# A change to a kernel

A Trainium2 kernel in raw Bass. Each change is traced through the code before it is run; then its result is given, and at the end why.

## The inputs

From the reference program:

~~~python
D_MODEL = 1024
BATCH = 1
SEQ = 512
DEPTH = 2
DEC_BATCH = 1
DEC_SEQ = 256
PAST_LEN = 128
N_MEM = 256
EPS = 1e-6
S5_WIDTH = D_MODEL // 2
S5_GROUP = 16
S5_GROUPS = S5_WIDTH // S5_GROUP
S5_STATE = 64
GLA_HEADS = 4
GLA_DV = (D_MODEL // 2) // GLA_HEADS
GLA_DK = GLA_DV // 2
GLA_RANK = 16
GLA_TAU = 16.0
GLA_CHUNK = 64
GLA_QK = GLA_HEADS * GLA_DK
GLA_V = GLA_HEADS * GLA_DV
EV_COLS = S5_WIDTH + 2 * GLA_QK + 2 * GLA_V + 2 * GLA_RANK
EV_SPLITS = (S5_WIDTH, S5_WIDTH + GLA_QK, S5_WIDTH + 2 * GLA_QK,
             S5_WIDTH + 2 * GLA_QK + GLA_V, S5_WIDTH + 2 * GLA_QK + 2 * GLA_V)
DIFF_HEADS = 8
DIFF_DK = 64
DIFF_DV = 2 * DIFF_DK
Q_BLOCK = 128
X_HEADS = 4
X_DH = D_MODEL // X_HEADS
D_FF = 4 * D_MODEL
N_EVEN = (DEPTH + 1) // 2
N_ODD = DEPTH // 2
kernel_name = "hybrid_s5_gla_diffattn_encoder"
~~~

The reference program's inputs, by name, type and shape:

~~~text
x_prompt: float32 [1, 512, 1024]
x_sample: float32 [1, 256, 1024]
mem_prompt: float32 [1, 256, 1024]
mem_sample: float32 [1, 256, 1024]
norm_mix: float32 [2, 1024]
norm_cross: float32 [2, 1024]
norm_mem: float32 [2, 1024]
norm_mlp: float32 [2, 1024]
ev_w_in: float32 [1, 1024, 2080]
ev_w_out: float32 [1, 1024, 1024]
s5_lambda_re: float32 [1, 2, 32, 64]
s5_lambda_im: float32 [1, 2, 32, 64]
s5_log_step: float32 [1, 2, 32]
s5_b_re: float32 [1, 2, 32, 64, 16]
s5_b_im: float32 [1, 2, 32, 64, 16]
s5_c_re: float32 [1, 2, 32, 16, 64]
s5_c_im: float32 [1, 2, 32, 16, 64]
s5_d: float32 [1, 32, 16]
s5_w_glu: float32 [1, 512, 512]
gla_w_gate: float32 [1, 2, 16, 256]
gla_b_gate: float32 [1, 2, 256]
gla_norm: float32 [1, 128]
od_w_in: float32 [1, 1024, 3072]
od_w_out: float32 [1, 1024, 1024]
diff_q_norm: float32 [1, 64]
diff_k_norm: float32 [1, 64]
diff_lambda_q1: float32 [1, 64]
diff_lambda_k1: float32 [1, 64]
diff_lambda_q2: float32 [1, 64]
diff_lambda_k2: float32 [1, 64]
diff_norm: float32 [1, 128]
x_w_q: float32 [2, 1024, 1024]
x_w_kv: float32 [2, 1024, 2048]
x_w_o: float32 [2, 1024, 1024]
x_q_norm: float32 [2, 256]
x_k_norm: float32 [2, 256]
mlp_w1: float32 [2, 1024, 4096]
mlp_w2: float32 [2, 4096, 1024]
~~~

## The kernel

This version passes the check below. Parts that the changes do not touch are left out, as marked.

~~~python
import math
from collections import deque
from contextlib import ExitStack
from itertools import zip_longest
import numpy as np
import concourse.bass as bass
from concourse import mybir
F32 = mybir.dt.float32
F32R = mybir.dt.float32r
U8 = mybir.dt.uint8
ALU = mybir.AluOpType
ACT = mybir.ActivationFunctionType
AX = mybir.AxisListType
P = 128
D = 1024
KT = D // P
TP, TS = 512, 256
T = TP + TS
TT = T // P
M = 512
UC = 256
# ... lines 22 to 25 left out
FB = 4
EPS = 1e-6
G, NS, GC = 32, 64, 16
SC = 8
NCH = T // SC
GB = 8
# ... lines 32 to 37 left out
XH = 4
# ... lines 39 to 48 left out
    at, out = 0, {}
    for name, w in widths:
        out[name] = (at, w)
        at += w
    return out, at
# ... lines 54 to 64 stand in the diff
        self.base = 0
    def at(self, n):
        return self.base + n
    def take(self, n):
        self.base += n
        return self.base - n
class Chain:
    def __init__(self, sig):
        self.sig = sig
        self.n = 0
        self.eng = None
        self.reg = None
    def start(self, eng):
        self.eng, self.n = eng, 0
# ... lines 79 to 92 left out
    def close(self):
        self.sig.base += self.n
        self.n = 0
def build(nc, params, x_in, mem_in, wstream, wt_in, wglr_in, wglu_in, wgate_in, bc_in, tab_in, u_dram, y_dram, k_dram, v_dram, out):
    ctx = ExitStack()
    with ctx:
        def sb(name, shape, dt=F32, on=ctx):
            return on.enter_context(nc.sbuf_tensor(name, shape, dt))
        def sig(name):
            return Signal(ctx, nc, name)
        par = sb("par", [P, NPAR])
        x = sb("x", [P, KT, T])
        gains = sb("gains", [P, 16])
# ... lines 106 to 108 left out
        sq = sb("sq", [P, 2, T], on=front)
        ps = ctx.enter_context(nc.psum_tensor("ps", [P, 8, 512], F32))
        def pcol(name, lo=0, n=None):
            a, w = COLS[name]
            return par[:, a + lo:a + lo + (w if n is None else n)]
        ident, ones, ones64 = pcol("ident"), pcol("ones"), pcol("ones64")
        def banks(b, n=T):
            return ps[:, b:b + 2, :].rearrange("p b n -> p (b n)")[:, 0:n]
        loaded = sig("loaded")
# ... lines 118 to 143 left out
        dma = {n: sig(n) for n in ("dma0", "dma1", "dma2", "dma3")}
# ... lines 145 to 148 left out
            def __init__(self, on, cols=T):
                serial[0] += 1
                n = serial[0]
                self.in_h = sb(f"in_h{n}", [P, KT, cols], F32R, on=on)
                self.in_l = sb(f"in_l{n}", [P, KT, cols], F32R, on=on)
                self.w_h = sb(f"w_h{n}", [P, SPL, KT, UC], F32R, on=on)
                self.w_l = sb(f"w_l{n}", [P, SPL, KT, UC], F32R, on=on)
# ... lines 156 to 179 left out
        def pe_product(pe, sp_, kind, g=0, rhs=None, ready=None, ready_at=0, cols=T, free_wait=None,
                       after=None):
# ... lines 182 to 225 left out
        def wait_tile(eng, n, g=0):
            eng.wait_ge(tile_done.sem, g * 8 + (tile_done.base + n + 1))
        def act_rsqrt(eng, dst, mean, square, src, scale, done=None):
# ... lines 229 to 238 left out
        def act_norm(eng, src, cols=T, loads=None, before_root=None, after_root=None):
# ... lines 240 to 251 left out
        def pe_norm(eng, cols=T):
# ... lines 253 to 259 left out
        def dve_norm(eng, src, gain, sp_, cols=T):
# ... lines 261 to 274 left out
        def act_norm_high(eng, sp_, cols=T):
# ... lines 276 to 278 left out
        def dve_split(eng, src, sp_, cols=T):
# ... lines 280 to 292 left out
        def head_norm_stage(items, mat, width, cols=T, extra=None):
# ... lines 294 to 352 left out
            def _(sp):
                sp.dma_start(par[:, :], params).then_inc(loaded.sem, 16)
                sp.dma_start(x[:, :, :], x_in.rearrange("(k p) t -> p k t", p=P)).then_inc(loaded.sem, 16)
                for s in range(RAW):
                    sp.dma_start(raw[:, s, :, :], wstream[s].rearrange("p (k n) -> p k n", k=KT))\
                        .then_inc(w_loaded[s].sem, 16)
                sp.wait_ge(loaded.sem, 32)
            @block.scalar
            def _(a):
                nc.scalar.preload_act_table_set("natural_log_exp_and_others")
# ... lines 363 to 376 left out
        def product_stage(src, kinds, evac, norm=None, cols=T, evac_engine="vector",
                          dve_pre=None, act_pre=None, dve_post=None, pe_post=None, heads=None, loads=None):
# ... lines 379 to 426 left out
                def _(sp):
                    if loads is not None:
                        loads[0](sp)
                    sp_weights(sp, n * UPP)
                @block.gpsimd
                def _(g):
                    pool_low(g, sp_, n * UPP)
# ... lines 434 to 495 left out
        def free(ins):
            return ins.then_inc(tile_free.sem, 1)
        def add_residual(v, g, i):
            free(nc.vector.tensor_tensor(x[:, i, :], banks(2 * (i % 2)), x[:, i, :], ALU.add))
        def s5_gla():
# ... lines 501 to 548 left out
                nc.scalar.activation(S["step"], pcol("lstep"), ACT.Exp).then_inc(pc_in.sem, 1)
# ... lines 550 to 601 left out
                def _(sp):
                    sp.dma_start(bin_[:, :, :, :], bc_in[0:2].rearrange("i p (g c) -> p i g c", c=GC)).then_inc(ld.sem, 16)
                    sp.dma_start(cc[:, :, :, :], bc_in[2:4].rearrange("i p (g c) -> p i g c", c=GC)).then_inc(ld.sem, 16)
                    sp.dma_start(wglr[:, :, :], wglr_in).then_inc(ld.sem, 16)
# ... lines 606 to 726 left out
                def _(a):
                    nc.scalar.activation(lr[:, :], banks(4)[0:32], ACT.Copy).then_inc(y_ready.sem, 1)
                    act_prep(a)
                @block.tensor
                def _(pe):
                    pe_prep(pe, 0, True)
                @block.gpsimd
                def _(g):
                    pool_chain.start(g)
                    pool_prep(0)
                    pool_chain.close()
# ... lines 738 to 785 left out
                    def _(g):
                        if more:
                            pool_chain.start(g)
                            pool_prep(b + 1)
                            pool_chain.close()
# ... lines 791 to 874 left out
                def _(sp):
                    sp.dma_start(b1[:, 0:4, :], y_dram.rearrange("(k p) s j -> p k (s j)", p=P)).then_inc(ld.sem, 16)
                    sp.dma_start(wglu[:, :, :], wglu_in).then_inc(ld.sem, 16)
# ... lines 878 to 890 left out
                def _(a):
                    for o in range(4):
                        a.wait_ge(vt_done.sem, vt_done.at(o + 1))
                        if o >= 2:
                            a.wait_ge(st_ready.sem, st_ready.at(o - 1))
                        nc.scalar.activation(et[:, o % 2, :], banks(2 * (o % 2)), ACT.Tanh, scale=0.5).then_inc(vt_ready.sem, 1)
# ... lines 897 to 940 left out
                def _(sp):
                    sp.dma_start(wg[:, :, :], wgate_in).then_inc(ld.sem, 16)
                    lo = TAB["masks"][0]
                    sp.dma_start(masks[:, :], tab_in[:, lo:lo + 2 * P]).then_inc(ld.sem, 16)
                    sp.wait_ge(ld.sem, ld.at(32))
                @block.scalar
                def _(a):
                    nc.scalar.preload_act_table_set("natural_log_exp_and_others")
# ... lines 949 to 1027 left out
                    def _(g):
                        for z in range(2):
                            g.wait_ge(d_out.sem, d_out.at(z + 1))
                            nc.gpsimd.tensor_tensor(qout[:, z, :], b1[:, 4 + t, :], gts[z][1], ALU.mult)
                            nc.gpsimd.tensor_tensor(qrel[:, z, :], b1[:, 4 + t, :], gts[z][2], ALU.mult)
# ... lines 1033 to 1096 left out
                    def _(a):
                        for hh in range(2):
                            a.wait_ge(oo_done.sem, oo_done.at(hh + 1))
                            nc.scalar.activation(act[:, 4 + 2 * t + hh, :], banks(4 + 2 * hh), ACT.Copy)
# ... lines 1101 to 1104 left out
                def _(a):
                    for h in range(GH):
                        nc.scalar.activation(gt[:, h, :], b2[:, 4 + h, :], ACT.Tanh, scale=0.5).then_inc(e_in.sem, 1)
                @block.vector
                def _(v):
                    dve_chain.start(v)
                    for h in range(GH):
                        v.wait_ge(e_in.sem, e_in.at(h + 1))
                        ts(gt[:, h, :], gt[:, h, :], 0.5, 0.5, ALU.mult, ALU.add)
                        tt(b2[:, 4 + h, :], b2[:, 4 + h, :], gt[:, h, :], ALU.mult)
                    dve_chain.close()
# ... lines 1116 to 1121 left out
                def _(a):
                    nc.scalar.preload_act_table_set("natural_log_exp_and_others")
                    for k in range(4):
                        nc.scalar.activation(b1[:, k, :], act[:, k, :], ACT.Copy)
            gl.close()
            head_norm_stage([([act[:, 4 + h, :]], [pcol("gnorm")], [b1[:, 4 + h, :]]) for h in range(GH)], ones, DV, extra=gate)
# ... lines 1128 to 1169 stand in the diff
            N = {"P": TP, "S": TS}
            BL = {"P": TP // P, "S": TS // P}
            GI = {"P": 0, "S": 1}
            fl = ExitStack()
# ... lines 1174 to 1178 left out
            in_h = {g: sb(f"in_h{g}", [P, KT, N[g]], F32R, on=fl) for g in "PS"}
            in_l = {g: sb(f"in_l{g}", [P, KT, N[g]], F32R, on=fl) for g in "PS"}
            hid_h, hid_l, R = {}, {}, {}
# ... lines 1182 to 1187 left out
            ring = {g: sb(f"ring{g}", [P, 2, N[g]], on=fl) for g in "PS"}
            acc = {g: sb(f"acc{g}", [P, N[g]], on=fl) for g in "PS"}
            y = {g: sb(f"y{g}", [P, N[g]], on=fl) for g in "PS"}
            rq = {g: sb(f"rq{g}", [P, XH * BL[g]], on=fl) for g in "PS"}
            at = sb("at", [P, 2, 512], on=fl)
# ... lines 1193 to 1195 left out
            def part(g, lo, k, n):
                return R[g][:, lo:lo + k * n].rearrange("p (k n) -> p k n", k=k)
            qx = {g: part(g, 0, KT, N[g]) for g in "PS"}
            km = {g: part(g, KT * N[g], KT, 256) for g in "PS"}
            vm = {g: part(g, KT * N[g] + 2048, 2, D) for g in "PS"}
# ... lines 1201 to 1206 stand in the diff
            wl = [sig(f"wl{i}") for i in range(NRAW)]
# ... lines 1208 to 1218 stand in the diff
                    z = gs[g]
                    self.root, self.new = z["sroot"].take(1) + 1, z["snew"].take(1) + 1
# ... lines 1221 to 1233 stand in the diff
                def __init__(self, g):
                    self.hx = gs[g]["hx"].take(KT)
                    self.m = {}
                def ready(self, k):
                    m = self.m[k]
                    return tf[m % 2].sem, m // 2 + 1
            class Cross:
                def __init__(self, g, layer):
                    self.g, self.layer = g, layer
                    self.halves = N[g] // 256
                    self.n = XH * self.halves
                    self.b = sc_done.take(self.n)
# ... lines 1246 to 1252 stand in the diff
                def __init__(self, g):
                    z = gs[g]
# ... lines 1255 to 1266 left out
                def ready(self, k):
                    return gs[self.g]["ar"].sem, self.ar + k + 1
                def item(self, c):
# ... lines 1270 to 1275 stand in the diff
                    self.kind, self.g, self.w0, self.ready, self.n = kind, g, w0, ready, n
                    self.rhs = (in_h[g], in_l[g]) if rhs is None else rhs
# ... lines 1278 to 1292 left out
            def later(*steps):
                queue.extend(steps)
            def tile(prod, i):
                prod.last = len(tiles)
                if prod.up is not None:
                    prod.up.m[i] = len(tiles)
                tiles.append((prod, i, len(tiles)))
                slots.append((tiles[-1], queue.popleft() if queue else []))
            def run(prod):
                for i in range(prod.n):
                    tile(prod, i)
            def drain():
                while queue:
                    slots.append((None, queue.popleft()))
            def norm_steps(nm, cuts):
                r = [[("nstat", nm), ("napply", nm, 0, cuts[0])]]
                for j, hi in enumerate(cuts):
                    r.append([("nfin", nm, cuts[j - 1] if j else 0, hi)])
                    if hi < KT:
                        r[-1].append(("napply", nm, hi, cuts[j + 1]))
                return r
            FINE, PAIRS = (1, 2, 3, 4, 6, 8), (2, 4, 6, 8)
            def cross_steps(a):
                return [[("cross", a, t)] for t in range(a.n + 2)]
            def diff_steps(d, qkv):
                return [[("diff", d, qkv, t)] for t in range(d.n + 4)]
            class Mlp:
                def __init__(self, g, layer, first, last):
                    self.order = []
                    for f in range(FB):
                        up = Up(g)
                        u = Product("up", g, WT[f"up{layer}{f}"], first.ready, up=up)
                        d = Product("res", g, WT[f"dn{layer}{f}"], up.ready, rhs=(hid_h[g], hid_l[g]), norm=last if f == FB - 1 else None)
                        self.order += [(p_, i) for p_ in (u, d) for i in range(KT)]
                def run(self, n):
# ... lines 1328 to 1356 stand in the diff
            mS.run(16)
            nP1 = Norm("P", "mix1")
# ... lines 1359 to 1371 left out
            nS = Norm("S", "cross1")
# ... lines 1373 to 1379 left out
            later([("qstat", q)], *cross_steps(a))
# ... lines 1381 to 1398 left out
            qp = Product("q", "P", WT["q1"], nP.ready)
            run(qp)
            ap_ = Cross("P", 1)
            ap_.stat, ap_.q_last = qp.stat, qp.last
            later([("qstat", qp)], *cross_steps(ap_))
            mS.run(11)
            drain()
            nP = Norm("P", "mlp1")
# ... lines 1407 to 1409 left out
            assert not mS.order
            mP = Mlp("P", 1, nP, None)
# ... lines 1412 to 1433 stand in the diff
                a.wait_ge(wl[n % NRAW].sem, 16 * (n // NRAW + 1))
                if n >= NHI:
                    a.wait_ge(td.sem, n - NHI + 1)
                nc.scalar.activation(whi[:, n % NHI, :, :], wraw[:, n % NRAW, :, :], ACT.Copy).then_inc(wh.sem, 1)
            def low(v, n):
                v.wait_ge(wh.sem, n + 1)
                nc.vector.tensor_tensor(wlo[:, n % NRAW, :, :], wraw[:, n % NRAW, :, :],
                                        whi[:, n % NHI, :, :].bitcast(F32), ALU.subtract).then_inc(wr.sem, 1)
# ... lines 1442 to 1448 stand in the diff
                pe.wait_ge(wr.sem, m + 1)
                if m >= 2:
                    pe.wait_ge(tf[m % 2].sem, m // 2)
# ... lines 1452 to 1459 left out
                last.then_inc(td.sem, 1)
            def pe_post(pe, t):
                prod, i, m = t
                g, z = prod.g, gs[prod.g]
# ... lines 1464 to 1479 stand in the diff
                    pe.wait_ge(tf[m % 2].sem, m // 2 + 1)
                    if i > 16:
                        pe.wait_ge(z["vcp"].sem, prod.vcp + i - 16)
                    for b in range(BL[g]):
                        last = nc.tensor.transpose(ps[:, 5, b * P:(b + 1) * P], ring[g][:, i % 2, b * P:(b + 1) * P], ident)
# ... lines 1485 to 1497 stand in the diff
                        pe.wait_ge(trc.sem, a.b)
                if t < a.n:
                    q_ = a.b + t
                    h, half = t // a.halves, t % a.halves
                    if q_ >= 2:
                        pe.wait_ge(expd.sem, q_ - 1)
                    for b in range(2):
                        for j in range(2):
                            lo = half * 256 + b * P
# ... lines 1507 to 1509 left out
            def pe_cross(pe, a, t):
# ... lines 1511 to 1520 left out
                    last.then_inc(tr.sem, 1)
                if 0 <= t - 2 < a.n:
# ... lines 1523 to 1528 stand in the diff
                    for j in range(2):
                        for kt in range(2):
# ... lines 1531 to 1550 left out
            def pe_diff(pe, a, qkv_, t):
# ... lines 1552 to 1561 left out
                if 0 <= t - 2 < a.n:
# ... lines 1563 to 1565 left out
                    if t == 2:
                        pe.wait_ge(z["vcp"].sem, qkv_.vcp + KT)
                    if b == 0 and h >= 2:
                        pe.wait_ge(z["an"].sem, a.an + h - 1)
                    for j in range(nk):
                        last = nc.tensor.matmul(ps[:, 6 + h % 2, b * P:(b + 1) * P], dv[g][:, j, h * P:(h + 1) * P],
                                                at[:, q_ % 2, j * P:(j + 1) * P], start=(j == 0), stop=(j == nk - 1))
# ... lines 1573 to 1579 stand in the diff
            def act_stat(a, s, ready=None):
                z = gs[s.g]
                a.wait_ge(*(ready or (z["ssum"].sem, s.sum)))
# ... lines 1583 to 1587 left out
            def act_square(a, nm, i, src):
                z = gs[nm.g]
                if i >= 2:
                    a.wait_ge(z["acd"].sem, nm.ac + max(1, i - 2))
                nc.scalar.activation(ring[nm.g][:, i % 2, :], src, ACT.Square).then_inc(z["sqd"].sem, 1)
            def act_tile(a, t):
                prod, i, m = t
                g, z, b = prod.g, gs[prod.g], m % 2
                acc_ps = ps[:, b, 0:N[g]]
                if prod.kind == "res":
# ... lines 1598 to 1603 stand in the diff
                        a.wait_ge(z["tqd"].sem, prod.tq + i // 2)
                    nc.scalar.activation(ring[g][:, i % 2, :], acc_ps, ACT.Square).then_inc(z["sqd"].sem, 1)
                    nc.scalar.activation(qx[g][:, i, :], acc_ps, ACT.Copy).then_inc(tf[b].sem, 1)
                elif prod.kind == "qkv":
                    a.wait_ge(td.sem, m + 1)
                    if 2 <= i < 18:
                        a.wait_ge(z["ssum"].sem, prod.stats[i - 2].sum)
                    if i >= 18:
                        a.wait_ge(z["vtr"].sem, prod.vtr + i - 17)
                    if i < 16:
                        nc.scalar.activation(ring[g][:, i % 2, :], acc_ps, ACT.Square).then_inc(z["sqd"].sem, 1)
# ... lines 1615 to 1618 left out
                elif prod.kind == "up":
                    a.wait_ge(td.sem, m + 1)
                    act_chain(nc.scalar.activation(acc_ps, acc_ps, ACT.Relu))
                    act_chain(nc.scalar.activation(acc_ps, acc_ps, ACT.Square))
                    nc.scalar.activation(hid_h[g][:, i, :], acc_ps, ACT.Copy).then_inc(z["hx"].sem, 1)
            def act_post(a, t):
# ... lines 1625 to 1632 stand in the diff
            def act_cross_exp(a, c_, t):
                g = c_.g
                if t == 1:
                    a.wait_ge(gs[g]["snew"].sem, c_.stat.new)
                if 0 <= t - 1 < c_.n:
                    q_ = c_.b + t - 1
                    h, half = (t - 1) // c_.halves, (t - 1) % c_.halves
# ... lines 1640 to 1674 left out
                    nc.scalar.activation(ring[g][:, 0, :], ps[:, 6 + h % 2, 0:N[g]], ACT.Square).then_inc(z["sqd"].sem, 1)
# ... lines 1676 to 1679 left out
                    a.wait_ge(z["an"].sem, d_.an + h + 1)
                    nc.scalar.activation(in_h[g][:, h, :], ring[g][:, 1, :], ACT.Copy).then_inc(z["ah"].sem, 1)
            def dve_stat(v, s):
                z, bank, to = gs[s.g], ps[:, 2, 0:s.n], s.to[:, 0:s.n]
                v.wait_ge(z["sroot"].sem, s.root)
                dve_chain(nc.vector.scalar_tensor_tensor(bank, bank, float(s.width * EPS), to, ALU.add, ALU.mult))
                dve_chain(nc.vector.scalar_tensor_tensor(bank, bank, -0.5 / s.width, to, ALU.mult, ALU.mult))
                nc.vector.scalar_tensor_tensor(to, bank, 1.5, to, ALU.add, ALU.mult).then_inc(z["snew"].sem, 1)
                v.wait_ge(z["snew"].sem, s.new)
# ... lines 1689 to 1692 left out
                v.wait_ge(z["sqd"].sem, nm.sq + i + 1)
                if i >= 2:
                    v.wait_ge(z["acd"].sem, nm.ac + i - 1)
                nc.vector.tensor_tensor(acc[g][:, :], ring[g][:, 0, :] if i == 1 else acc[g][:, :], ring[g][:, i % 2, :], ALU.add)\
                    .then_inc(z["acd"].sem, 1)
            def dve_tile(v, t):
                prod, i, m = t
                g, z, b = prod.g, gs[prod.g], m % 2
                if prod.kind == "res":
                    v.wait_ge(td.sem, m + 1)
                    nc.vector.tensor_tensor(x[:, i, cols(g)], ps[:, b, 0:N[g]], x[:, i, cols(g)], ALU.add).then_inc(tf[b].sem, 1)
                    if prod.norm is not None:
# ... lines 1705 to 1710 stand in the diff
                        .then_inc(tf[b].sem, 1)
# ... lines 1712 to 1717 stand in the diff
                if prod.kind == "qkv" and i < 16:
                    dve_stat(v, prod.stats[i])
                    dst = (dq, dk)[i // 8][g][:, i % 8, :]
                    gain = gains[:, 8 + i:9 + i] if i < 8 else pcol("dk")
                    nc.vector.scalar_tensor_tensor(dst, dst, gain, y[g][:, :], ALU.mult, ALU.mult).then_inc(z["ap"].sem, 1)
                if prod.kind == "qkv" and i >= 16:
                    v.wait_ge(z["vtr"].sem, prod.vtr + i - 15)
                    nc.vector.tensor_copy(dv[g][:, :, (i - 16) * P:(i - 15) * P], ps[:, 5, 0:N[g]].rearrange("p (b n) -> p b n", n=P))\
                        .then_inc(z["vcp"].sem, 1)
            def dve_apply(v, nm, lo, hi):
                g, z = nm.g, gs[nm.g]
# ... lines 1729 to 1735 stand in the diff
                for k in range(lo, hi):
                    v.wait_ge(z["ah"].sem, nm.ah + k + 1)
                    nc.vector.tensor_tensor(in_l[g][:, k, :], ring[g][:, k % 2, :], in_h[g][:, k, :].bitcast(F32), ALU.subtract)\
                        .then_inc(z["ar"].sem, 1)
            def dve_cross_prob(v, a, t):
                if 0 <= t - 1 < a.n:
                    q_ = a.b + t - 1
                    s_ = st[:, q_ % 2, :]
# ... lines 1744 to 1747 left out
            def dve_cross_max(v, a, t):
                g = a.g
                if t < a.n:
                    q_ = a.b + t
                    h, half = t // a.halves, t % a.halves
# ... lines 1753 to 1785 left out
                        .then_inc(z["an"].sem, 1)
# ... lines 1787 to 1810 left out
                        .then_inc(z["ar"].sem, 1)
            with nc.Block() as block:
# ... lines 1813 to 1825 stand in the diff
                            store(sp, m)
                    sp.wait_ge(stored.sem, 16 * 2 * KT)
# ... lines 1828 to 1852 left out
                def _(a):
# ... lines 1854 to 1859 left out
                    for t, steps in slots:
# ... lines 1861 to 1872 left out
                            act_post(a, before)
                        before = t
# ... lines 1875 to 1881 stand in the diff
                                act_stat(a, step[1].stat, (gs[step[1].g]["tqd"].sem, step[1].tq + XH))
                            elif step[0] == "cross":
# ... lines 1884 to 1891 left out
                def _(v):
# ... lines 1893 to 1929 left out
                                dve_diff_out(v, step[1], step[3])
# ... lines 1931 to 1938 stand in the diff
    import numpy as _np
# ... lines 1940 to 1943 left out
    def cols(v):
        return v.reshape(-1, P).T
# ... lines 1946 to 1949 left out
    for layer in range(DEPTH):
# ... lines 1951 to 1953 left out
    for name, src in (("dq", "diff_q_norm"), ("dk", "diff_k_norm")):
# ... lines 1955 to 1976 left out
    def units(a):
        n = a.shape[1] // UC
# ... lines 1979 to 1991 stand in the diff
            late[f"dn{layer}{fb}"] = w["mlp_w2"][layer][fb * 1024:(fb + 1) * 1024]
# ... lines 1993 to 2021 left out
~~~

## The check

Each version is built for the chip and then run in the instruction-level simulator with its race detector on. The run must end, and the outputs must be finite and agree with the reference within bounds. A version can fail by a data race, a semaphore race, a deadlock, NaN or inf, wrong values, a read of memory that it has not written, or a refusal by the build. The simulator fills memory that was never written with NaN and refuses most reads of bytes that still belong to an earlier tile.

## Change 1, to the kernel above

~~~diff
--- before.py
+++ after.py
@@ -54,11 +54,11 @@
 COLS, NPAR = _param_columns()
 TAB = {"dist": (0, DIST), "masks": (DIST, 256), "chunkmask": (DIST + 256, 96)}
 NTAB = DIST + 256 + 96
-WT_ORDER = ["q0", "o0"] + [f"{n}0{fb}" for fb in range(FB) for n in ("up", "dn")] + ["din", "dout", "q1", "o1"] \
+WT_ORDER = ["kv0", "kv1", "q0", "o0"] + [f"{n}0{fb}" for fb in range(FB) for n in ("up", "dn")] + ["din", "dout", "q1", "o1"] \
     + [f"{n}1{fb}" for fb in range(FB) for n in ("up", "dn")]
 WT = {}
 for _n in WT_ORDER:
-    WT[_n] = sum(24 if _p == "din" else 8 for _p in WT_ORDER[:WT_ORDER.index(_n)])
+    WT[_n] = sum({"din": 24, "kv0": 16, "kv1": 16}.get(_p, 8) for _p in WT_ORDER[:WT_ORDER.index(_n)])
 class Signal:
     def __init__(self, ctx, nc, name):
         self.sem = ctx.enter_context(nc.semaphore(name))
@@ -1128,42 +1128,6 @@
             local.close()
             product_stage(b1, ["ffff"], add_residual)
             outer.close()
-        def memory_kv(layer):
-            local, l_mem = ExitStack(), ExitStack()
-            km = sb(f"km{layer}", [P, KT, M], on=local)
-            vm = sb(f"vm{layer}", [P, 4, D], on=local)
-            mem = sb(f"mem{layer}", [P, KT, M], on=l_mem)
-            mem_halves = (dma["dma0"], dma["dma1"])
-            def load_mem(sp):
-                for i, s_ in enumerate(mem_halves):
-                    sp.dma_start(mem[:, 4 * i:4 * i + 4, :], mem_in[512 * i:512 * i + 512].rearrange("(k p) t -> p k t", p=P))\
-                        .then_inc(s_.sem, 16)
-            def evac_mem(a, g, i):
-                if g == 0:
-                    free(nc.scalar.activation(km[:, i, :], ps[:, 2 * (i % 2), :], ACT.Copy))
-                else:
-                    s, half = i // 2, i % 2
-                    free(nc.scalar.activation(vm[:, 2 * half:2 * half + 2, s * UC:(s + 1) * UC],
-                                              ps[:, 2 * half, :].rearrange("p (j n) -> p j n", j=2), ACT.Copy))
-            product_stage(mem, ["ffff", "tttt"], evac_mem, norm=f"mem{layer}", cols=M, evac_engine="scalar",
-                          heads=(1, 2, ones, 256, lambda n: km[:, n, :],
-                                 lambda n: gains[:, 2 + 2 * layer + n % 2:3 + 2 * layer + n % 2]),
-                          loads=(load_mem, {4 * i: (s_.sem, s_.at(16)) for i, s_ in enumerate(mem_halves)}))
-            for s_ in mem_halves:
-                s_.base += 16
-            l_mem.close()
-            kv = dma["dma2"]
-            with nc.Block() as block:
-                @block.sync
-                def _(sp):
-                    for g in range(2):
-                        sp.dma_start(k_dram[layer, g].rearrange("p (k m) -> p k m", k=KT), km[:, :, 256 * g:256 * g + 256])\
-                            .then_inc(kv.sem, 16)
-                        sp.dma_start(v_dram[layer, g].rearrange("p (j d) -> p j d", j=2), vm[:, 2 * g:2 * g + 2, :])\
-                            .then_inc(kv.sem, 16)
-                    sp.wait_ge(kv.sem, kv.at(64))
-            kv.base += 64
-            local.close()
         def trunk_tail():
             NRAW, NHI = 5, 4
             LO = {"P": 0, "S": TP}
@@ -1201,6 +1165,10 @@
             dq = {g: part(g, 0, KT, N[g]) for g in "PS"}
             dk = {g: part(g, KT * N[g], KT, N[g]) for g in "PS"}
             dv = {g: part(g, 2 * KT * N[g], BL[g], D) for g in "PS"}
+            mem = part("P", 0, KT, TP)
+            ktmp = part("P", 10240, 4, TP).rearrange("p (r j) n -> p r j n", r=2)
+            vtmp = sb("vtmp", [P, 2, TP], on=fl)
+            ymem = R["P"][:, 9728:9728 + TP]
             es = part("P", 8192, 6, 256).rearrange("p (r b) n -> p r b n", r=3)
             scb = {"S": part("P", 8192, 4, 256).rearrange("p (r z) n -> p r z n", r=2),
                    "P": part("S", 4096, 4, 512).rearrange("p (r z) n -> p r z n", r=2)}
@@ -1208,11 +1176,14 @@
             wh, wr, td = sig("wh"), sig("wr"), sig("td")
             tf = [sig(f"tf{i}") for i in range(2)]
             gs = {g: {n: sig(f"{n}_{g}") for n in ("sqd", "acd", "ssum", "sroot", "snew", "an", "ah", "ar", "ap", "hx",
-                                                   "qad", "tqd", "vtr", "vcp", "kvl", "tst")} for g in "PS"}
+                                                   "qad", "tqd", "vtr", "vcp", "kvl", "tst", "kad", "ksc")} for g in "PS"}
             sc_done, neg, expd, prob, tr, trc, outd, ofree = (sig(f"att_{n}") for n in (
                 "sc", "neg", "exp", "prob", "tr", "trc", "out", "ofree"))
             lam_a, disl = sig("lam_a"), sig("disl")
             stored = sig("stored")
+            meml, kvo = sig("meml"), sig("kvo")
+            def cols(g, lo=0, n=None):
+                return slice(LO[g] + lo, LO[g] + lo + (N[g] if n is None else n))
             class Stat:
                 def __init__(self, g, mat, n, width, to):
                     self.g, self.mat, self.n, self.width, self.to = g, mat, n, width, to
@@ -1221,13 +1192,18 @@
                     self.sum = None if mat is None else z["ssum"].take(1) + 1
                     self.use = None
             class Norm:
-                def __init__(self, g, gain):
+                def __init__(self, g, gain, src=None, root=None, stat=True):
                     z = gs[g]
-                    self.g, self.gain = g, gain
-                    self.sq, self.ac = z["sqd"].take(KT), z["acd"].take(KT - 1)
-                    self.stat = Stat(g, ones, N[g], D, y[g])
+                    self.g, self.gain, self.src = g, gain, x[:, :, cols(g)] if src is None else src
+                    self.root = y[g] if root is None else root
+                    self.loaded = None
+                    if stat:
+                        self.sq, self.ac = z["sqd"].take(KT), z["acd"].take(KT - 1)
+                        self.stat = Stat(g, ones, N[g], D, self.root)
                     self.an, self.ah, self.ar = z["an"].take(KT), z["ah"].take(KT), z["ar"].take(KT)
-                    self.stat.use = (z["an"], self.an + KT)
+                    if stat:
+                        self.stat.use = (z["an"], self.an + KT) if root is None else None
+                    self.after = None
                 def ready(self, k):
                     return gs[self.g]["ar"].sem, self.ar + k + 1
             class Up:
@@ -1246,7 +1222,9 @@
                     for s_ in (neg, expd, prob, tr, trc, outd):
                         s_.take(self.n)
                     self.ob = ofree.take(self.n)
-                    self.kv = gs[g]["kvl"].take(32) + 32
+                    self.mem = None
+                    if layer > 0:
+                        self.kv = gs[g]["kvl"].take(32) + 32
                 def ready(self, k):
                     return ofree.sem, self.ob + (k // 2) * self.halves + self.halves
             class Diff:
@@ -1270,6 +1248,18 @@
                     return c // BL[self.g], c % BL[self.g]
                 def last(self, c):
                     return 0 <= c < self.n and c % BL[self.g] == BL[self.g] - 1
+            class Memory:
+                def __init__(self, layer, ready):
+                    z = gs["P"]
+                    self.kind, self.g, self.w0, self.ready, self.n, self.layer = "mem", "P", WT[f"kv{layer}"], ready, 2 * KT, layer
+                    self.rhs, self.norm, self.up = (in_h["P"], in_l["P"]), None, None
+                    self.sq, self.kad, self.ksc = z["sqd"].take(KT), z["kad"].take(XH), z["ksc"].take(XH)
+                    self.vtr, self.vcp = z["vtr"].take(KT), z["vcp"].take(KT)
+                    self.stats = [Stat("P", ones, TP, 256, y["P"]) for _ in range(XH)]
+                    for h in range(XH):
+                        self.stats[h].use = (z["ksc"], self.ksc + h + 1)
+                    self.out = 64 * XH * layer
+                    self.first = None
             class Product:
                 def __init__(self, kind, g, w0, ready, n=KT, rhs=None, norm=None, up=None, layer=0):
                     z = gs[g]
@@ -1328,29 +1318,44 @@
                     for p_, i in self.order[:n]:
                         tile(p_, i)
                     self.order = self.order[n:]
-            nS, nP = Norm("S", "cross0"), Norm("P", "cross0")
-            later([("squares", nS)], *norm_steps(nS, PAIRS), [("squares", nP)])
+            def memory(mk):
+                for h in range(XH):
+                    for i in (2 * h, 2 * h + 1, KT + 2 * h, KT + 2 * h + 1):
+                        tile(mk, i)
+            nS, n0 = Norm("S", "cross0"), Norm("P", "mem0", mem, ymem)
+            later([("squares", nS)], *norm_steps(nS, PAIRS), [("squares", n0)])
             drain()
             q = Product("q", "S", WT["q0"], nS.ready)
-            later(*norm_steps(nP, FINE))
+            later(*norm_steps(n0, FINE))
             run(q)
+            m0 = Memory(0, n0.ready)
             a = Cross("S", 0)
-            a.stat, a.q_last = q.stat, q.last
-            qp = Product("q", "P", WT["q0"], nP.ready)
-            later([("qstat", q)], *cross_steps(a))
-            run(qp)
+            a.stat, a.q_last, a.mem = q.stat, q.last, m0
+            later([("qstat", q)], [], [], [], [])
+            for st_ in cross_steps(a)[:3]:
+                later(st_, [], [], [])
+            memory(m0)
+            later(*cross_steps(a)[3:])
             drain()
             nS = Norm("S", "mlp0")
-            ap_ = Cross("P", 0)
-            ap_.stat, ap_.q_last = qp.stat, qp.last
-            later([("qstat", qp)], *cross_steps(ap_)[:7])
+            n1 = Norm("P", "mem1", mem, ymem, stat=False)
+            n1.after = m0
+            later([("napply", n1, 0, 1)], *norm_steps(n1, FINE)[1:])
             run(Product("res", "S", WT["o0"], a.ready, norm=nS))
-            for s_, c_ in zip_longest(norm_steps(nS, PAIRS), cross_steps(ap_)[7:], fillvalue=[]):
-                later(s_ + c_)
-            drain()
+            m1 = Memory(1, n1.ready)
+            later([], *norm_steps(nS, PAIRS))
+            memory(m1)
             nS1 = Norm("S", "mix1")
             mS = Mlp("S", 0, nS, nS1)
-            mS.run(48)
+            nP = Norm("P", "cross0")
+            later([("squares", nP)], *norm_steps(nP, FINE))
+            mS.run(10)
+            qp = Product("q", "P", WT["q0"], nP.ready)
+            run(qp)
+            ap_ = Cross("P", 0)
+            ap_.stat, ap_.q_last, ap_.mem = qp.stat, qp.last, m0
+            later([("qstat", qp)], *cross_steps(ap_))
+            mS.run(38)
             nP = Norm("P", "mlp0")
             run(Product("res", "P", WT["o0"], ap_.ready, norm=nP))
             later([], *norm_steps(nP, FINE))
@@ -1412,22 +1417,39 @@
             mP.run(8 * KT)
             slots.append((None, []))
             NT = len(tiles)
-            outs = {}
+            outs, kvs = {}, {}
             for prod, i, m in tiles:
                 if prod.kind == "res" and prod.w0 == WT[f"dn1{FB - 1}"]:
                     outs[m] = (prod.g, i)
-            def cols(g, lo=0, n=None):
-                return slice(LO[g] + lo, LO[g] + lo + (N[g] if n is None else n))
+                if prod.kind == "mem" and prod.layer and (i % 2 == 1 or i >= KT):
+                    kvs[m] = (prod, i)
             def load_weights(sp, n):
                 prod, i, m = tiles[n]
                 if n >= NRAW:
                     sp.wait_ge(td.sem, n - NRAW + 1)
                 sp.dma_start(wraw[:, n % NRAW, :, :], wt_in[prod.w0 + i].rearrange("p (k n) -> p k n", k=KT)).then_inc(wl[n % NRAW].sem, 16)
             def store(sp, m):
+                if m in kvs:
+                    mk, i = kvs[m]
+                    z, h = gs["P"], i % KT // 2
+                    if i < KT:
+                        sp.wait_ge(z["ksc"].sem, mk.ksc + h + 1)
+                    else:
+                        sp.wait_ge(z["vcp"].sem, mk.vcp + i - KT + 1)
+                    for n_ in range(2):
+                        to = slice(256 * n_, 256 * n_ + 256)
+                        if i < KT:
+                            sp.dma_start(k_dram[mk.layer, n_].rearrange("p (k m) -> p k m", k=KT)[:, 2 * h:2 * h + 2, :],
+                                         ktmp[:, h % 2, :, to]).then_inc(kvo.sem, 16)
+                        else:
+                            sp.dma_start(v_dram[mk.layer, n_].rearrange("p (j d) -> p j d", j=2)[:, :, (i - KT) * P:(i - KT + 1) * P],
+                                         vtmp[:, i % 2, to].rearrange("p (j n) -> p j n", j=2)).then_inc(kvo.sem, 16)
+                    return
                 g, i = outs[m]
                 sp.wait_ge(tf[m % 2].sem, m // 2 + 1)
                 sp.dma_start(out.rearrange("(k p) t -> p k t", p=P)[:, i, cols(g)], x[:, i, cols(g)]).then_inc(stored.sem, 16)
             def load_kv(eng, g, layer):
+                eng.wait_ge(kvo.sem, 24 * 16)
                 eng.dma_start(km[g], k_dram[layer, GI[g]].rearrange("p (k m) -> p k m", k=KT)).then_inc(gs[g]["kvl"].sem, 16)
                 eng.dma_start(vm[g], v_dram[layer, GI[g]].rearrange("p (j d) -> p j d", j=2)).then_inc(gs[g]["kvl"].sem, 16)
             def high(a, n):
@@ -1442,7 +1464,7 @@
             pe_last = [None]
             def pe_bank(pe, s):
                 if pe_last[0] is not None:
-                    pe.wait_ge(gs[pe_last[0].g]["snew"].sem, pe_last[0].new)
+                    pe.wait_ge(*pe_last[0])
                 pe_last[0] = s
             def pe_tile(pe, t):
                 prod, i, m = t
@@ -1464,16 +1486,27 @@
                 if prod.kind == "q" and i % 2 == 1:
                     h = i // 2
                     if h == 0:
-                        pe_bank(pe, prod.stat)
+                        pe_bank(pe, (z["snew"].sem, prod.stat.new))
                     pe.wait_ge(z["qad"].sem, prod.qa + h + 1)
                     for b in range(BL[g]):
                         c = h * BL[g] + b
                         last = nc.tensor.matmul(ps[:, 2, c:c + 1], ring[g][:, 1, b * P:(b + 1) * P], ones[:, 0:1],
                                                 start=True, stop=True)
                     last.then_inc(z["tqd"].sem, 1)
+                if prod.kind == "mem" and i < KT and i % 2 == 1:
+                    h = i // 2
+                    pe_bank(pe, (z["snew"].sem, prod.stats[h].new))
+                    pe.wait_ge(z["kad"].sem, prod.kad + h + 1)
+                    nc.tensor.matmul(ps[:, 2, :], ones, ring[g][:, 1, :], start=True, stop=True).then_inc(z["ssum"].sem, 1)
+                if prod.kind == "mem" and i >= KT:
+                    pe_bank(pe, (z["vcp"].sem, prod.vcp + i - KT + 1))
+                    pe.wait_ge(tf[m % 2].sem, m // 2 + 1)
+                    for b in range(4):
+                        last = nc.tensor.transpose(ps[:, 2, b * P:(b + 1) * P], ring[g][:, i % 2, b * P:(b + 1) * P], ident)
+                    last.then_inc(z["vtr"].sem, 1)
                 if prod.kind == "qkv" and i < 16:
                     s = prod.stats[i]
-                    pe_bank(pe, s)
+                    pe_bank(pe, (z["snew"].sem, s.new))
                     pe.wait_ge(z["sqd"].sem, prod.sq + i + 1)
                     nc.tensor.matmul(ps[:, 2, 0:s.n], s.mat, ring[g][:, i % 2, :], start=True, stop=True).then_inc(z["ssum"].sem, 1)
                 if prod.kind == "qkv" and i >= 16:
@@ -1485,13 +1518,16 @@
                     last.then_inc(z["vtr"].sem, 1)
             def pe_nstat(pe, nm):
                 z = gs[nm.g]
-                pe_bank(pe, nm.stat)
+                pe_bank(pe, (z["snew"].sem, nm.stat.new))
                 pe.wait_ge(z["acd"].sem, nm.ac + KT - 1)
                 nc.tensor.matmul(ps[:, 2, 0:N[nm.g]], ones, acc[nm.g][:, :], start=True, stop=True).then_inc(z["ssum"].sem, 1)
             def pe_cross_scores(pe, a, t):
                 g = a.g
+                if t < a.n and t % a.halves == 0 and a.mem is not None:
+                    pe.wait_ge(gs["P"]["ksc"].sem, a.mem.ksc + t // a.halves + 1)
                 if t == 0:
-                    pe.wait_ge(gs[g]["kvl"].sem, a.kv)
+                    if a.mem is None:
+                        pe.wait_ge(gs[g]["kvl"].sem, a.kv)
                     pe.wait_ge(tf[a.q_last % 2].sem, a.q_last // 2 + 1)
                     if a.b > 0:
                         pe.wait_ge(expd.sem, a.b)
@@ -1523,6 +1559,8 @@
                     c = t - 2
                     q_ = a.b + c
                     h = c // a.halves
+                    if a.mem is not None and c % a.halves == 0:
+                        pe.wait_ge(gs["P"]["vcp"].sem, a.mem.vcp + 2 * h + 2)
                     pe.wait_ge(trc.sem, q_ + 1)
                     if a.ob + c >= 1:
                         pe.wait_ge(ofree.sem, a.ob + c)
@@ -1573,7 +1611,7 @@
                     last.then_inc(outd.sem, 1)
                 if a.last(t - 3):
                     h = (t - 3) // BL[g]
-                    pe_bank(pe, a.stats[h])
+                    pe_bank(pe, (z["snew"].sem, a.stats[h].new))
                     pe.wait_ge(z["sqd"].sem, a.sq + h + 1)
                     nc.tensor.matmul(ps[:, 2, 0:N[g]], ones, ring[g][:, 0, :], start=True, stop=True).then_inc(z["ssum"].sem, 1)
             act_y = {"P": None, "S": None}
@@ -1598,6 +1636,24 @@
                     if prod.norm is not None:
                         a.wait_ge(tf[b].sem, m // 2 + 1)
                         act_square(a, prod.norm, i, x[:, i, cols(g)])
+                elif prod.kind == "mem":
+                    h, j = i % KT // 2, i % 2
+                    a.wait_ge(td.sem, m + 1)
+                    if i < KT:
+                        if h >= 1:
+                            a.wait_ge(z["vtr"].sem, prod.vtr + 2 * h - 1 + j)
+                        nc.scalar.activation(ring[g][:, j, :], acc_ps, ACT.Square).then_inc(z["sqd"].sem, 1)
+                        if h >= 2:
+                            a.wait_ge(z["ksc"].sem, prod.ksc + h - 1)
+                            if prod.layer:
+                                a.wait_ge(kvo.sem, 64 * (h - 2) + 32)
+                        nc.scalar.activation(ktmp[:, h % 2, j, :], acc_ps, ACT.Copy).then_inc(tf[b].sem, 1)
+                    else:
+                        if j == 0:
+                            a.wait_ge(z["kad"].sem, prod.kad + h + 1)
+                        else:
+                            a.wait_ge(z["ssum"].sem, prod.stats[h].sum)
+                        nc.scalar.activation(ring[g][:, j, :], acc_ps, ACT.Copy).then_inc(tf[b].sem, 1)
                 elif prod.kind == "q":
                     a.wait_ge(td.sem, m + 1)
                     if i >= 2:
@@ -1625,8 +1681,12 @@
                 prod, i, m = t
                 if prod.kind == "qkv" and i < 16:
                     act_stat(a, prod.stats[i])
+                if prod.kind == "mem" and i < KT and i % 2 == 1:
+                    act_stat(a, prod.stats[i // 2])
             def act_fin(a, nm, lo, hi):
                 z = gs[nm.g]
+                if lo == 0 and nm.after is not None:
+                    a.wait_ge(td.sem, nm.after.last + 1)
                 for k in range(lo, hi):
                     a.wait_ge(z["an"].sem, nm.an + k + 1)
                     nc.scalar.activation(in_h[nm.g][:, k, :], ring[nm.g][:, k % 2, :], ACT.Copy).then_inc(z["ah"].sem, 1)
@@ -1705,6 +1765,9 @@
                         dve_sum(v, prod.norm, i - 1)
                         if i == KT - 1:
                             dve_sum(v, prod.norm, i)
+                elif prod.kind == "mem" and i < KT and i % 2 == 1:
+                    v.wait_ge(z["sqd"].sem, prod.sq + i + 1)
+                    nc.vector.tensor_tensor(ring[g][:, 1, :], ring[g][:, 0, :], ring[g][:, 1, :], ALU.add).then_inc(z["kad"].sem, 1)
                 elif prod.kind == "up":
                     v.wait_ge(z["hx"].sem, prod.up.hx + i + 1)
                     nc.vector.tensor_tensor(hid_l[g][:, i, :], ps[:, b, 0:N[g]], hid_h[g][:, i, :].bitcast(F32), ALU.subtract)\
@@ -1712,6 +1775,27 @@
             def dve_post(v, t):
                 prod, i, m = t
                 g, z = prod.g, gs[prod.g]
+                if prod.kind == "mem" and i < KT and i % 2 == 1:
+                    h = i // 2
+                    dve_stat(v, prod.stats[h])
+                    for j in range(2):
+                        gain = gains[:, 2 + 2 * prod.layer + j:3 + 2 * prod.layer + j]
+                        for n_, g_ in enumerate("PS"):
+                            k_ = ktmp[:, h % 2, j, n_ * M // 2:(n_ + 1) * M // 2]
+                            last = nc.vector.scalar_tensor_tensor(k_ if prod.layer else km[g_][:, 2 * h + j, :], k_, gain,
+                                                                  y["P"][:, n_ * M // 2:(n_ + 1) * M // 2], ALU.mult, ALU.mult)
+                    last.then_inc(z["ksc"].sem, 1)
+                if prod.kind == "mem" and i >= KT:
+                    v.wait_ge(z["vtr"].sem, prod.vtr + i - KT + 1)
+                    if prod.layer:
+                        if i >= KT + 2:
+                            v.wait_ge(kvo.sem, 64 * ((i - KT) // 2 - 1) + 48 + 16 * (i % 2))
+                        nc.vector.tensor_copy(vtmp[:, i % 2, :], ps[:, 2, :]).then_inc(z["vcp"].sem, 1)
+                    else:
+                        for n_, g_ in enumerate("PS"):
+                            last = nc.vector.tensor_copy(vm[g_][:, :, (i - KT) * P:(i - KT + 1) * P],
+                                                         ps[:, 2, n_ * 256:(n_ + 1) * 256].rearrange("p (j n) -> p j n", j=2))
+                        last.then_inc(z["vcp"].sem, 1)
                 if prod.kind == "q" and i % 2 == 1:
                     v.wait_ge(z["sqd"].sem, prod.sq + i + 1)
                     nc.vector.tensor_tensor(ring[g][:, 1, :], ring[g][:, 0, :], ring[g][:, 1, :], ALU.add).then_inc(z["qad"].sem, 1)
@@ -1729,7 +1813,7 @@
                 for k in range(lo, hi):
                     if k >= 2:
                         v.wait_ge(z["ar"].sem, nm.ar + k - 1)
-                    nc.vector.scalar_tensor_tensor(ring[g][:, k % 2, :], x[:, k, cols(g)], pcol(nm.gain, k, 1), y[g][:, :],
+                    nc.vector.scalar_tensor_tensor(ring[g][:, k % 2, :], nm.src[:, k, :], pcol(nm.gain, k, 1), nm.root[:, :],
                                                    ALU.mult, ALU.mult).then_inc(z["an"].sem, 1)
             def dve_fin(v, nm, lo, hi):
                 g, z = nm.g, gs[nm.g]
@@ -1813,13 +1897,12 @@
                 @block.sync
                 def _(sp):
                     sp.dma_start(dist[:, :], tab_in[:, TAB["dist"][0]:TAB["dist"][0] + DIST]).then_inc(disl.sem, 16)
-                    for n in range(NRAW):
+                    load_weights(sp, 0)
+                    load_weights(sp, 1)
+                    sp.dma_start(mem, mem_in.rearrange("(k p) t -> p k t", p=P)).then_inc(meml.sem, 16)
+                    for n in range(2, NT):
                         load_weights(sp, n)
-                    load_kv(sp, "S", 0)
-                    load_kv(sp, "P", 0)
-                    for n in range(NRAW, NT):
-                        load_weights(sp, n)
-                        if n - NRAW - 1 in outs:
+                        if n - NRAW - 1 in outs or n - NRAW - 1 in kvs:
                             store(sp, n - NRAW - 1)
                     for m in range(NT - NRAW - 1, NT):
                         if m in outs:
@@ -1875,7 +1958,9 @@
                         for step in steps:
                             if step[0] == "squares":
                                 for i in range(KT):
-                                    act_square(a, step[1], i, x[:, i, cols(step[1].g)])
+                                    if step[1].src is mem and i == 0:
+                                        a.wait_ge(meml.sem, 16)
+                                    act_square(a, step[1], i, step[1].src[:, i, :])
                             elif step[0] == "nstat":
                                 act_stat(a, step[1].stat)
                             elif step[0] == "qstat":
@@ -1931,8 +2016,6 @@
                     dve_chain.close()
             fl.close()
         s5_gla()
-        memory_kv(0)
-        memory_kv(1)
         front.close()
         trunk_tail()
 def kernel(**inputs):
@@ -1979,13 +2062,13 @@
         return a.reshape(KT, P, n, UC).transpose(2, 1, 0, 3).reshape(n, P, KT * UC)
     ev = w["ev_w_in"][0]
     u_, q_, k_, v_, og_, glr_ = _np.split(ev, [512, 768, 1024, 1536, 2048], axis=1)
-    parts = [units(_np.concatenate([u_, q_, k_], 1)), units(_np.concatenate([v_, og_], 1)), units(w["ev_w_out"][0]),
-             units(w["x_w_kv"][0]), units(w["x_w_kv"][1])]
+    parts = [units(_np.concatenate([u_, q_, k_], 1)), units(_np.concatenate([v_, og_], 1)), units(w["ev_w_out"][0])]
     def tiles(a):
         n = a.shape[1] // P
         return a.reshape(KT, P, n, P).transpose(2, 1, 0, 3).reshape(n, P, KT * P)
     late = {"din": w["od_w_in"][0], "dout": w["od_w_out"][0]}
     for layer in range(DEPTH):
+        late[f"kv{layer}"] = w["x_w_kv"][layer]
         late[f"q{layer}"], late[f"o{layer}"] = w["x_w_q"][layer], w["x_w_o"][layer]
         for fb in range(FB):
             late[f"up{layer}{fb}"] = w["mlp_w1"][layer][:, fb * 1024:(fb + 1) * 1024]
~~~

### Trace

1. The diff in order.
- `WT_ORDER` gains `kv0` and `kv1`, 16 tiles each, and `units` loses them.
- `memory_kv` is removed.
- New views: `mem`, `ktmp`, `ymem` in `R["P"]`, and `vtmp`, new SBUF of 2*512*4 = 4096 bytes per partition.
- New semaphores: `kad`, `ksc`, `meml`, `kvo`. `cols` moves up.
- `Norm` takes a source, a root and `stat=False`. `Cross` takes `mem`. A class `Memory` is added.
- The schedule is rebuilt around `memory(m0)` and `memory(m1)`.
- `store` writes K and V to DRAM, and `load_kv` waits `kvo`.
- `pe_bank` takes a (semaphore, value) pair for bank 2.
- PE, ACT and DVE gain branches for kind `mem`.
- The sync queue loads `mem` after two weight tiles, and the host packing changes.

2. Weight offsets. `kv0` starts at 0, `kv1` at 16, `q0` at 32. `Memory.n` is 16: tiles 0..7 are K columns and 8..15 are V columns. `late["kv0"]` is 1024 by 2048, so `tiles` yields 16. The offsets agree.

3. Do the views in `R["P"]` collide? Offsets in floats: `mem` 0..4096, `km` 4096..6144, `vm` 6144..8192, `es` 8192..9728, `ymem` 9728..10240, `ktmp` 10240..12288. `dv["P"]` already starts at 8192 and has 4*1024 floats, so the tensor reaches 12288. The views with offsets listed above are disjoint. `qx["P"]` covers the bytes of `mem`, but the P query product is queued only after both memory products. The remaining SBUF total cannot be formed from the printed lines.

4. Who writes `mem` before its first read? The sync DMA increments `meml` by 16, and ACT waits `meml.sem, 16` before square 0. DVE reads `mem` in `napply` after `snew`, which follows the squares through `acd`, `ssum` and `sroot`. That read is ordered.

5. Is `in_h["P"]` overwritten for layer 1 while layer 0 still reads it? `act_fin` waits `td` for `nm.after.last + 1` when `lo == 0`. `dve_fin` then waits `ah`, so `in_l` follows too. Closed.

6. Ring slots within `Memory`. For h = 1, j = 0, ACT waits `vtr + 1`, the transpose of V tile 8 from slot 0. For j = 1 it waits `vtr + 2`. The V copy with j = 0 waits `kad`, after which the sum has read slot 0. With j = 1 it waits `ssum`, after which PE has read slot 1. These close.

7. `ktmp` for layer 0: head 2 overwrites slot 0 after `ksc + 1`, when the gain pass for head 0 has read it. DVE writes `km` and `vm` directly, and PE waits `ksc` and `vcp` in the cross steps. Closed.

8. For layer 1 the last readers of `ktmp` and `vtmp` are DMAs. The selection is `prod.layer and (i % 2 == 1 or i >= KT)`, so each head has three stored tiles: one K and two V. The body is `for n_ in range(2)` in both arms, each with `.then_inc(kvo.sem, 16)`. That makes six DMAs and 96 counts per head. Over four heads it is 24 DMAs, 384 counts, which equals the `24 * 16` in `load_kv`.

9. Tile order per head is K, K, V, V. The cumulative `kvo` counts in issue order are:
- head 0: K0 32, V tile 8 64, V tile 9 96;
- head 1: K1 128, V tile 10 160, V tile 11 192;
- head 2 ends at 288, head 3 at 384.

10. The DVE wait is `64 * ((i - KT) // 2 - 1) + 48 + 16 * (i % 2)`. The first trip is i = 10, which gives 48. It then overwrites all of `vtmp[:, 0, :]`, whose previous readers are the two DMAs of V tile 8. Even with completion in issue order, 48 covers only the first of them. For i = 11 the wait is 64, while the readers of slot 1 end at 96. For i = 14 it is 176, while V tile 12 ends at 256.

11. The ACT wait is `64 * (h - 2) + 32`. At h = 2 it is 32, which matches K0 in issue order. At h = 3 it is 96, while the K1 stores that read `ktmp` slot 1 end at 128. The stride of 64 disagrees with the 96 of step 8.

12. Does anything else order those reads? The sync queue waits `vcp`, `ksc` or `td` before issuing; none of these is a wait on a store's own semaphore. No printed line in `store` or `load_weights` waits `kvo`. Only `load_kv` takes the full total.

13. What meets the value 48? Four DMAs, K0 twice and V tile 8 twice, can be in flight together on one semaphore, and V tile 9's pair may join. The Trainium skill's page "DMA: Bandwidth & Descriptors" states that completion is not FIFO per issuing engine, and that two DMAs in flight sharing one semaphore let a wait pass on the other one's increments. So, by the count alone, 48 can be reached by different sets of increments. Even the nominally matching wait of 32 is on this shared semaphore. The other printed streams use one semaphore per slot (`wl`, `w_loaded`) or wait a full total (`loaded`, `kvl`).

14. Could the sync queue block first? `store` of tile m follows `load_weights(m + 6)`, which needs `td` at m + 2. For i = 10, position 6 of the product, 48 needs the stores of positions 1 and 2, hence tiles through position 3. These are complete by then. For i = 14, 176 needs eleven DMAs, through position 7. No cycle appears.

15. Bank 2: `pe_bank` waits the `snew` or `vcp` of the previous user, and DVE evacuates before either. After m1, `squares` of the new P norm writes ring slots 0 and 1. Whether PE's last transposes are ordered before it depends on omitted loop lines, so that stays open, and it comes later than step 10.

16. Weighing. The layer 0 product shows no fault. In layer 1 the first `kvo` wait, at V tile 10, is partial on a semaphore shared by several DMAs, and its count is below that of the second store of V tile 8. The partial wait is met before the overwrite it should guard, so a semaphore race is the likelier first report. A data race on `vtmp` is the close alternative.

Verdict before the run: it fails with a semaphore race (chance of passing: 6 in 100).

### Result

The version failed with a data race.

~~~text
RaceCondition: Single-core race (core 0)
WRITE(ringP) without proper synchronization with prior op READ(ringP) which is PE instruction #3314, but this WRITE is only synchronized with PE instructions through #3312.
Prior Instruction I-6458 :  PE Matmult out=[dt.float32@ps_set+1152:[[4096, 128], [1, 128]]] in=[dt.float32@par_set+214:[[598, 128], [1, 128]], dt.float32@ringP_set+640:[[1024, 128], [1, 128]]] start_tensor_calc=True stop_tensor_calc=True is_transpose=True tile_size=(128, 128) tile_position=(0, 0) 
Current Instruction I-18127 : ACT Activation out=[dt.float32@ringP_set+512:[[1024, 128], [1, 512]]] in=[dt.float32@x_set+768:[[6144, 128], [1, 512]], 0, 1, 0] func=ActivationFunctionType.Square  update:S[sqd_P]++1
~~~

## Trying a fix

The message's WRITE is an ACT Square of `x` tile 1 into `ringP` slot 1 (+512): square 1 of `nP`. The READ, PE #3314, is the `b=1` transpose (ring +640, bank 2 +128) of V tile 15 of `m1`. `later([("squares", nP)], ...)` lands on the first `mS` tile. Likely PE finishes that tile (#3312) before `pe_post` of V tile 15, so ACT's `td` wait misses the transposes. Step 15 left this open. ACT must wait for the eighth `vtr` of `m1`; an explicit wait needs no left-out loop order. The same slip, reuse without counting the slot's last reader, stands in the `kvo` waits: heads add 96, the formulas step by 64. One semaphore per slot, 32 per use, mends them.

~~~diff
--- before.py
+++ after.py
@@ -1182,5 +1182,5 @@
             lam_a, disl = sig("lam_a"), sig("disl")
             stored = sig("stored")
-            meml, kvo = sig("meml"), sig("kvo")
+            meml, kvo = sig("meml"), [sig(f"kvo{i}") for i in range(4)]
             def cols(g, lo=0, n=None):
                 return slice(LO[g] + lo, LO[g] + lo + (N[g] if n is None else n))
@@ -1349,4 +1349,5 @@
             mS = Mlp("S", 0, nS, nS1)
             nP = Norm("P", "cross0")
+            nP.after = m1
             later([("squares", nP)], *norm_steps(nP, FINE))
             mS.run(10)
@@ -1441,8 +1442,8 @@
                         if i < KT:
                             sp.dma_start(k_dram[mk.layer, n_].rearrange("p (k m) -> p k m", k=KT)[:, 2 * h:2 * h + 2, :],
-                                         ktmp[:, h % 2, :, to]).then_inc(kvo.sem, 16)
+                                         ktmp[:, h % 2, :, to]).then_inc(kvo[h % 2].sem, 16)
                         else:
                             sp.dma_start(v_dram[mk.layer, n_].rearrange("p (j d) -> p j d", j=2)[:, :, (i - KT) * P:(i - KT + 1) * P],
-                                         vtmp[:, i % 2, to].rearrange("p (j n) -> p j n", j=2)).then_inc(kvo.sem, 16)
+                                         vtmp[:, i % 2, to].rearrange("p (j n) -> p j n", j=2)).then_inc(kvo[2 + i % 2].sem, 16)
                     return
                 g, i = outs[m]
@@ -1450,5 +1451,6 @@
                 sp.dma_start(out.rearrange("(k p) t -> p k t", p=P)[:, i, cols(g)], x[:, i, cols(g)]).then_inc(stored.sem, 16)
             def load_kv(eng, g, layer):
-                eng.wait_ge(kvo.sem, 24 * 16)
+                for s_, n_ in zip(kvo, (64, 64, 128, 128)):
+                    eng.wait_ge(s_.sem, n_)
                 eng.dma_start(km[g], k_dram[layer, GI[g]].rearrange("p (k m) -> p k m", k=KT)).then_inc(gs[g]["kvl"].sem, 16)
                 eng.dma_start(vm[g], v_dram[layer, GI[g]].rearrange("p (j d) -> p j d", j=2)).then_inc(gs[g]["kvl"].sem, 16)
@@ -1647,5 +1649,5 @@
                             a.wait_ge(z["ksc"].sem, prod.ksc + h - 1)
                             if prod.layer:
-                                a.wait_ge(kvo.sem, 64 * (h - 2) + 32)
+                                a.wait_ge(kvo[h % 2].sem, 32 * (h // 2))
                         nc.scalar.activation(ktmp[:, h % 2, j, :], acc_ps, ACT.Copy).then_inc(tf[b].sem, 1)
                     else:
@@ -1790,5 +1792,5 @@
                     if prod.layer:
                         if i >= KT + 2:
-                            v.wait_ge(kvo.sem, 64 * ((i - KT) // 2 - 1) + 48 + 16 * (i % 2))
+                            v.wait_ge(kvo[2 + i % 2].sem, 32 * ((i - KT) // 2))
                         nc.vector.tensor_copy(vtmp[:, i % 2, :], ps[:, 2, :]).then_inc(z["vcp"].sem, 1)
                     else:
@@ -1959,4 +1961,6 @@
                             if step[0] == "squares":
                                 for i in range(KT):
+                                    if step[1].after is not None and i == 0:
+                                        a.wait_ge(gs[step[1].g]["vtr"].sem, step[1].after.vtr + KT)
                                     if step[1].src is mem and i == 0:
                                         a.wait_ge(meml.sem, 16)
~~~

The `vtr` wait covers all transposes of `m1`, and PE needs nothing from the later squares to reach them. Each `kvo` wait now takes every increment issued on its slot; the next pair follows `ksc` or `vcp`, hence the wait. Totals 64, 64, 128, 128 make the 384 needed. Three more semaphores are the added cost. Reuse of `ktmp` bytes by `dv["P"]` and left-out waits around `load_kv` could still hide a fault, so success is somewhat likelier than not. Chance of passing: 66 in 100.

The patched version passed the check.

The run confirms that the patched version is clean in the simulator; it was not run on a chip. The `vtr` wait cures the reported fault. Square 0 now waits for V tile 15 although its slot needs only tile 14. That PE runs the first `mS` tile ahead of these transposes is inferred from the message's numbers; the PE loop is left out. The `kvo` hunk was not tested alone, so its need is unproven by a run. `dv["P"]` later covers `ktmp`; its order behind the last stores rests on left-out lines.

## Why change 1 failed

The Trainium skill's overview says engines run in parallel unless a semaphore orders them, so on a chip the square could overwrite V before PE reads it. `act_square` waits on `acd` only for `i >= 2`, so its first two writes have no wait of their own. Before the change the `nP` squares were queued beside those of `nS`, ahead of the P query product, and no memory tile used this ring.

The trace in hindsight. Step 15 reached the place and left it open; the order of PE's loop is indeed left out, so the printed lines could not decide it. They do show that neither `act_square`, with its `if i >= 2:`, nor ACT's `vtr` waits, which inside `m1` end at +6 of 8, order the first two squares behind the transposes of V tiles 14 and 15. Step 6 checked the ring only inside `Memory`, not the next ACT writer after it. `n1` has `stat=False`, so its first ring writer is DVE, whose `dve_post` already waits for each transpose.

Steps 8 to 11 recount correctly: 96 per head against a stride of 64. But the failing run gave no `kvo` report, although the layer 1 product precedes the squares in ACT's program. Step 16 was wrong to rank it as the checker's first report. The DMA page says that shared, partial waits can pass early, though no run showed it here. The patched version has one semaphore per slot instead.

To carry over. When a step that fills a shared ring is moved behind a different user of that ring, check that its first write to each slot is ordered after the previous user's last read of that slot, by a wait of the writing engine on that read or through a chain of other waits; a wait that starts at i >= 2 guards only reuse within the step.
